# Per-stage norm and attention-head semaphore groups moved from a namespace helper to two small classes

A Trainium2 kernel in raw Bass, reviewed for correctness before it was run.

## The reference

~~~python
import jax, jax.numpy as jnp
from jax import lax
import numpy as np
D_MODEL = 1024
BATCH = 1
SEQ = 512
DEPTH = 2
N_MIXERS = 2
N_POOL_LAYERS = (DEPTH + N_MIXERS - 1) // N_MIXERS
N_MLA_LAYERS = DEPTH // N_MIXERS
EXPAND = 2
POOL_WIDTH = EXPAND * D_MODEL
POOL_WINDOWS = (2, 4, 8, 16)
N_POOL_GROUPS = len(POOL_WINDOWS)
POOL_GROUP = POOL_WIDTH // N_POOL_GROUPS
N_HEADS = 16
QK_NOPE_DIM = 128
QK_ROPE_DIM = 64
QK_HEAD_DIM = QK_NOPE_DIM + QK_ROPE_DIM
V_HEAD_DIM = 128
Q_LORA_RANK = 384
KV_LORA_RANK = 256
MLA_WIDTH = N_HEADS * V_HEAD_DIM
MLA_IN_WIDTH = Q_LORA_RANK + KV_LORA_RANK + QK_ROPE_DIM + MLA_WIDTH
ROPE_THETA = 10000.0
Q_BLOCK = 128
EPS = 1e-6
def rmsnorm(x, g):
    xf = x.astype(jnp.float32)
    inv = lax.rsqrt(jnp.mean(xf * xf, axis=-1, keepdims=True) + EPS)
    return (xf * inv).astype(x.dtype) * g
def causal_window_mean(u, w):
    S = u.shape[1]
    cs = jnp.cumsum(u.astype(jnp.float32), axis=1)
    shifted = jnp.pad(cs, ((0, 0), (w, 0), (0, 0)))[:, :S]
    count = jnp.minimum(jnp.arange(1, S + 1), w).astype(jnp.float32)
    return ((cs - shifted) / count[None, :, None]).astype(u.dtype)
def pool_layer(x, norm_g, w_in, w_group, scale, w_out):
    B, S, _ = x.shape
    h = rmsnorm(x, norm_g)
    uz = h @ w_in
    u, z = uz[..., :POOL_WIDTH], uz[..., POOL_WIDTH:]
    ug = u.reshape(B, S, N_POOL_GROUPS, POOL_GROUP)
    pooled = jnp.stack([causal_window_mean(ug[:, :, g], w)
                        for g, w in enumerate(POOL_WINDOWS)], axis=2) - ug
    mixed = jnp.einsum('bsgc,gcd->bsgd', pooled, w_group).reshape(B, S, POOL_WIDTH) * scale
    y = mixed * jax.nn.silu(z)
    return x + y @ w_out
def rope_tables(positions, dtype):
    inv_freq = 1.0 / (ROPE_THETA ** (jnp.arange(0, QK_ROPE_DIM, 2, dtype=jnp.float32) / QK_ROPE_DIM))
    ang = positions.astype(jnp.float32)[..., None] * inv_freq
    return jnp.cos(ang).astype(dtype), jnp.sin(ang).astype(dtype)
def apply_rope(t, cos, sin):
    half = QK_ROPE_DIM // 2
    t1, t2 = t[..., :half], t[..., half:]
    return jnp.concatenate([t1 * cos - t2 * sin, t2 * cos + t1 * sin], axis=-1)
def causal_mla_attention(q_nope, q_rope, k_nope, k_rope, v):
    B, S, H, _ = q_nope.shape
    nb = S // Q_BLOCK
    scale = QK_HEAD_DIM ** -0.5
    key_pos = jnp.arange(S)
    def to_blocks(t):
        return t.reshape(B, nb, Q_BLOCK, *t.shape[2:]).swapaxes(0, 1)
    def one_block(args):
        qn, qr, start = args
        s = (jnp.einsum('bqhd,bkhd->bhqk', qn, k_nope)
             + jnp.einsum('bqhr,bkr->bhqk', qr, k_rope)).astype(jnp.float32) * scale
        q_pos = start + jnp.arange(Q_BLOCK)
        mask = q_pos[:, None] >= key_pos[None, :]
        s = jnp.where(mask, s, jnp.finfo(jnp.float32).min)
        p = jax.nn.softmax(s, axis=-1).astype(v.dtype)
        return jnp.einsum('bhqk,bkhd->bqhd', p, v)
    starts = jnp.arange(nb, dtype=jnp.int32) * Q_BLOCK
    out = lax.map(one_block, (to_blocks(q_nope), to_blocks(q_rope), starts))
    return out.swapaxes(0, 1).reshape(B, S, H, V_HEAD_DIM)
def mla_layer(x, cos, sin, norm_g, w_in, q_norm_g, w_q_b, kv_norm_g, w_kv_b, w_out):
    B, S, _ = x.shape
    h = rmsnorm(x, norm_g)
    proj = h @ w_in
    o1 = Q_LORA_RANK
    o2 = o1 + KV_LORA_RANK
    o3 = o2 + QK_ROPE_DIM
    q_lat, kv_lat, k_rope, z = proj[..., :o1], proj[..., o1:o2], proj[..., o2:o3], proj[..., o3:]
    q = (rmsnorm(q_lat, q_norm_g) @ w_q_b).reshape(B, S, N_HEADS, QK_HEAD_DIM)
    q_nope, q_rope = q[..., :QK_NOPE_DIM], q[..., QK_NOPE_DIM:]
    kv = (rmsnorm(kv_lat, kv_norm_g) @ w_kv_b).reshape(B, S, N_HEADS, QK_NOPE_DIM + V_HEAD_DIM)
    k_nope, v = kv[..., :QK_NOPE_DIM], kv[..., QK_NOPE_DIM:]
    q_rope = apply_rope(q_rope, cos[:, :, None, :], sin[:, :, None, :])
    k_rope = apply_rope(k_rope, cos, sin)
    o = causal_mla_attention(q_nope, q_rope, k_nope, k_rope, v)
    y = o.reshape(B, S, MLA_WIDTH) * jax.nn.silu(z)
    return x + y @ w_out
def first_inputs(seed: int = 0) -> dict:
    key = jax.random.key(seed)
    ks = jax.random.split(key, 16)
    nrm = jax.random.normal
    Lp, Lm = N_POOL_LAYERS, N_MLA_LAYERS
    x = nrm(ks[0], (BATCH, SEQ, D_MODEL), jnp.float32)
    positions = jnp.broadcast_to(jnp.arange(SEQ, dtype=jnp.int32)[None, :], (BATCH, SEQ))
    return {
        "x": x,
        "positions": positions,
        "pool_norm": 1.0 + 0.02 * nrm(ks[1], (Lp, D_MODEL), jnp.float32),
        "pool_w_in": nrm(ks[2], (Lp, D_MODEL, 2 * POOL_WIDTH), jnp.float32) * D_MODEL ** -0.5,
        "pool_w_group": nrm(ks[3], (Lp, N_POOL_GROUPS, POOL_GROUP, POOL_GROUP), jnp.float32) * POOL_GROUP ** -0.5,
        "pool_scale": 1.0 + 0.02 * nrm(ks[4], (Lp, POOL_WIDTH), jnp.float32),
        "pool_w_out": nrm(ks[5], (Lp, POOL_WIDTH, D_MODEL), jnp.float32) * POOL_WIDTH ** -0.5,
        "mla_norm": 1.0 + 0.02 * nrm(ks[6], (Lm, D_MODEL), jnp.float32),
        "mla_w_in": nrm(ks[7], (Lm, D_MODEL, MLA_IN_WIDTH), jnp.float32) * D_MODEL ** -0.5,
        "mla_q_norm": 1.0 + 0.02 * nrm(ks[8], (Lm, Q_LORA_RANK), jnp.float32),
        "mla_w_q_b": nrm(ks[9], (Lm, Q_LORA_RANK, N_HEADS * QK_HEAD_DIM), jnp.float32) * Q_LORA_RANK ** -0.5,
        "mla_kv_norm": 1.0 + 0.02 * nrm(ks[10], (Lm, KV_LORA_RANK), jnp.float32),
        "mla_w_kv_b": nrm(ks[11], (Lm, KV_LORA_RANK, N_HEADS * (QK_NOPE_DIM + V_HEAD_DIM)), jnp.float32) * KV_LORA_RANK ** -0.5,
        "mla_w_out": nrm(ks[12], (Lm, MLA_WIDTH, D_MODEL), jnp.float32) * MLA_WIDTH ** -0.5,
        "final_norm": 1.0 + 0.02 * nrm(ks[13], (D_MODEL,), jnp.float32),
    }
def first_block(x, positions, pool_norm, pool_w_in, pool_w_group, pool_scale, pool_w_out,
              mla_norm, mla_w_in, mla_q_norm, mla_w_q_b, mla_kv_norm, mla_w_kv_b, mla_w_out,
              final_norm):
    cos, sin = rope_tables(positions, x.dtype)
    for i in range(DEPTH):
        j = i // N_MIXERS
        if i % N_MIXERS == 0:
            x = pool_layer(x, pool_norm[j], pool_w_in[j], pool_w_group[j], pool_scale[j], pool_w_out[j])
        else:
            x = mla_layer(x, cos, sin, mla_norm[j], mla_w_in[j], mla_q_norm[j], mla_w_q_b[j],
                          mla_kv_norm[j], mla_w_kv_b[j], mla_w_out[j])
    return rmsnorm(x, final_norm)
DEPTH_2 = 1
CHUNK = 64
SGU_CHUNK = 128
HEAD_DIM = 64
D_ATTN = D_MODEL // 2
N_ATTN_HEADS = D_ATTN // HEAD_DIM
D_SGU = D_MODEL // 2
SGU_GROUP_DIM = 64
N_SGU_GROUPS = D_SGU // SGU_GROUP_DIM
D_MIX = D_ATTN + D_SGU
D_IN = 3 * D_ATTN + N_ATTN_HEADS + 2 * D_SGU
D_FF = -(-8 * D_MODEL // (3 * 256)) * 256
def rms_norm(x, g):
    xf = x.astype(jnp.float32)
    y = xf * lax.rsqrt(jnp.mean(xf * xf, axis=-1, keepdims=True) + EPS)
    return (y * g.astype(jnp.float32)).astype(x.dtype)
def layer_norm(x, g, b):
    xf = x.astype(jnp.float32)
    mu = jnp.mean(xf, axis=-1, keepdims=True)
    xc = xf - mu
    y = xc * lax.rsqrt(jnp.mean(xc * xc, axis=-1, keepdims=True) + EPS)
    return (y * g.astype(jnp.float32) + b.astype(jnp.float32)).astype(x.dtype)
def forgetting_attention(q, k, v, log_f):
    B, S, H, Dh = q.shape
    nb = S // Q_BLOCK
    c_bhs = jnp.cumsum(log_f, axis=1).transpose(0, 2, 1)
    q_blocks = q.reshape(B, nb, Q_BLOCK, H, Dh).transpose(1, 0, 2, 3, 4)
    cq_blocks = c_bhs.reshape(B, H, nb, Q_BLOCK).transpose(2, 0, 1, 3)
    starts = jnp.arange(nb, dtype=jnp.int32) * Q_BLOCK
    key_pos = jnp.arange(S, dtype=jnp.int32)
    scale = Dh ** -0.5
    def one_block(args):
        qb, cqb, start = args
        s = jnp.einsum('bqhd,bkhd->bhqk', qb, k).astype(jnp.float32) * scale
        s = s + cqb[..., :, None] - c_bhs[..., None, :]
        q_pos = start + jnp.arange(Q_BLOCK, dtype=jnp.int32)
        causal = key_pos[None, :] <= q_pos[:, None]
        s = jnp.where(causal, s, -jnp.inf)
        p = jax.nn.softmax(s, axis=-1).astype(v.dtype)
        return jnp.einsum('bhqk,bkhd->bqhd', p, v)
    out = lax.map(one_block, (q_blocks, cq_blocks, starts))
    return out.transpose(1, 0, 2, 3, 4).reshape(B, S, H * Dh)
def spatial_gating(z, ln_g, ln_b, w_s, b_s):
    B, S, _ = z.shape
    zu, zv = jnp.split(z, 2, axis=-1)
    zv = layer_norm(zv, ln_g, ln_b)
    nc = S // SGU_CHUNK
    zv = zv.reshape(B, nc, SGU_CHUNK, N_SGU_GROUPS, SGU_GROUP_DIM)
    pos = jnp.arange(SGU_CHUNK, dtype=jnp.int32) // CHUNK
    mask = (pos[None, :] <= pos[:, None]).astype(w_s.dtype)
    w = w_s * mask[None]
    mixed = jnp.einsum('gij,bcjgd->bcigd', w, zv) + b_s.T[None, None, :, :, None]
    return zu * mixed.reshape(B, S, D_SGU)
def second_inputs(seed: int = 0) -> dict:
    key = jax.random.key(seed)
    ks = jax.random.split(key, 14)
    f32 = jnp.float32
    nrm = lambda k, shape, s: jax.random.normal(k, shape, f32) * s
    head_bias = jnp.linspace(1.0, 5.0, N_ATTN_HEADS, dtype=f32)
    return {
        'x': jax.random.normal(ks[0], (BATCH, SEQ, D_MODEL), f32),
        'mix_norm_g': 1.0 + nrm(ks[1], (DEPTH_2, D_MODEL), 0.05),
        'w_in': nrm(ks[2], (DEPTH_2, D_MODEL, D_IN), D_MODEL ** -0.5),
        'b_f': head_bias[None, :] + nrm(ks[3], (DEPTH_2, N_ATTN_HEADS), 0.1),
        'sgu_ln_g': 1.0 + nrm(ks[4], (DEPTH_2, D_SGU), 0.05),
        'sgu_ln_b': nrm(ks[5], (DEPTH_2, D_SGU), 0.02),
        'w_s': nrm(ks[6], (DEPTH_2, N_SGU_GROUPS, SGU_CHUNK, SGU_CHUNK), 0.5 * SGU_CHUNK ** -0.5),
        'b_s': 1.0 + nrm(ks[7], (DEPTH_2, N_SGU_GROUPS, SGU_CHUNK), 0.1),
        'out_norm_g': 1.0 + nrm(ks[8], (DEPTH_2, D_MIX), 0.05),
        'w_out': nrm(ks[9], (DEPTH_2, D_MIX, D_MODEL), D_MIX ** -0.5),
        'ffn_norm_g': 1.0 + nrm(ks[10], (DEPTH_2, D_MODEL), 0.05),
        'w_gate_up': nrm(ks[11], (DEPTH_2, D_MODEL, 2 * D_FF), D_MODEL ** -0.5),
        'w_down': nrm(ks[12], (DEPTH_2, D_FF, D_MODEL), D_FF ** -0.5),
        'final_norm_g': 1.0 + nrm(ks[13], (D_MODEL,), 0.05),
    }
def second_block(x, mix_norm_g, w_in, b_f, sgu_ln_g, sgu_ln_b, w_s, b_s, out_norm_g, w_out,
              ffn_norm_g, w_gate_up, w_down, final_norm_g):
    B, S, _ = x.shape
    for l in range(DEPTH_2):
        xn = rms_norm(x, mix_norm_g[l])
        h = xn @ w_in[l]
        q, k, v, f_logit, z = jnp.split(
            h, [D_ATTN, 2 * D_ATTN, 3 * D_ATTN, 3 * D_ATTN + N_ATTN_HEADS], axis=-1)
        q = q.reshape(B, S, N_ATTN_HEADS, HEAD_DIM)
        k = k.reshape(B, S, N_ATTN_HEADS, HEAD_DIM)
        v = v.reshape(B, S, N_ATTN_HEADS, HEAD_DIM)
        log_f = jax.nn.log_sigmoid(f_logit.astype(jnp.float32) + b_f[l].astype(jnp.float32))
        attn = forgetting_attention(q, k, v, log_f)
        sgu = spatial_gating(jax.nn.gelu(z, approximate=False),
                             sgu_ln_g[l], sgu_ln_b[l], w_s[l], b_s[l])
        merged = jnp.concatenate(
            [rms_norm(attn, out_norm_g[l, :D_ATTN]), rms_norm(sgu, out_norm_g[l, D_ATTN:])], axis=-1)
        x = x + merged @ w_out[l]
        xn = rms_norm(x, ffn_norm_g[l])
        gate, up = jnp.split(xn @ w_gate_up[l], 2, axis=-1)
        x = x + (jax.nn.silu(gate) * up) @ w_down[l]
    return rms_norm(x, final_norm_g)
def setup_inputs(seed=0):
    out = dict(first_inputs(seed))
    for name, value in second_inputs(seed + 1).items():
        if name != "x":
            out[name + "_2"] = value
    return out
def reference(
    x, positions, pool_norm, pool_w_in, pool_w_group, pool_scale, pool_w_out, mla_norm,
    mla_w_in, mla_q_norm, mla_w_q_b, mla_kv_norm, mla_w_kv_b, mla_w_out, final_norm,
    mix_norm_g_2, w_in_2, b_f_2, sgu_ln_g_2, sgu_ln_b_2, w_s_2, b_s_2, out_norm_g_2, w_out_2,
    ffn_norm_g_2, w_gate_up_2, w_down_2, final_norm_g_2,
):
    x = first_block(
        x, positions, pool_norm, pool_w_in, pool_w_group, pool_scale, pool_w_out, mla_norm,
        mla_w_in, mla_q_norm, mla_w_q_b, mla_kv_norm, mla_w_kv_b, mla_w_out, final_norm,
    )
    return second_block(
        x, mix_norm_g_2, w_in_2, b_f_2, sgu_ln_g_2, sgu_ln_b_2, w_s_2, b_s_2, out_norm_g_2,
        w_out_2, ffn_norm_g_2, w_gate_up_2, w_down_2, final_norm_g_2,
    )
_drawn_inputs = setup_inputs
def setup_inputs(seed=0):
    import zlib
    import numpy as np
    out = dict(_drawn_inputs(seed))
    spreads = {}
    factors = {'pool_norm': 3.101,
     'pool_scale': 4.881,
     'mla_norm': 8.0,
     'mla_q_norm': 8.0,
     'mla_kv_norm': 8.0,
     'sgu_ln_g_2': 5.489,
     'sgu_ln_b_2': 32.084}
    for name, (base, spread) in spreads.items():
        noise = np.random.default_rng([zlib.crc32(name.encode()), seed]).standard_normal(out[name].shape)
        drawn = base * np.exp(spread * noise) if base else spread * noise
        out[name] = __import__('jax').numpy.asarray(drawn.astype(out[name].dtype))
    for name, factor in factors.items():
        out[name] = (out[name] * factor).astype(out[name].dtype)
    return out
~~~

## The kernel before

This version passed the check below.

Parts that the change does not touch are left out, as marked.

~~~python
from contextlib import ExitStack
from types import SimpleNamespace
import numpy as np
import concourse.bass as bass
from concourse import mybir
P = 128
S = 512
NB = S // P
D = 1024
DC = D // P
POOL_W = 2048
WINDOWS = (2, 4, 8, 16)
PAD = max(WINDOWS)
PC = POOL_W // P
PG = PC // len(WINDOWS)
HEADS, NOPE, ROPE, VD = 16, 128, 64, 128
HALF = ROPE // 2
QC, KC = 384 // P, 256 // P
LC = QC + KC
MLA_SCALE = float(NOPE + ROPE) ** -0.5
GH = P // HALF
GROUPS = HEADS // GH
FOX_HEADS, FOX_D = 8, 64
FOX_PAIRS = FOX_HEADS // 2
D_ATTN = FOX_HEADS * FOX_D
SGU_G, SGU_D = 8, 64
D_SGU = SGU_G * SGU_D
AC = D_ATTN // P
SC = D_SGU // P
SGU_HALF = 64
FF = 2816
FC = FF // P
EPS = 1e-6
MASKED = -1e30
ROW = [P * b * (b + 1) // 2 for b in range(NB + 1)]
COLUMN = [sum(S - P * c for c in range(b)) for b in range(NB + 1)]
SCORE_BANK = (0, 0, 1, 2)
SCORE_AT = (0, P, 0, 0)
TWO_PI = 6.283185307179586
TWO_PI_PARTS = (6.28125, 0.0019340515136718750, 1.2556659146e-06)
ROUNDER = 12582912.0
COLUMN_SIZES = (("pool_norm", DC), ("pool_scale", PC), ("mla_norm", DC), ("q_norm", QC), ("kv_norm", KC),
                ("final_norm", DC), ("mix_norm", DC), ("out_norm", DC), ("ffn_norm", DC),
                ("final_norm_2", DC), ("b_s", SGU_G), ("inv_freq", 1), ("rope_sign", 1))
COLUMNS = {name: sum(n for _, n in COLUMN_SIZES[:i]) for i, (name, _) in enumerate(COLUMN_SIZES)}
N_COLUMNS = sum(n for _, n in COLUMN_SIZES)
TILE_SIZES = (("pool_u", PC), ("pool_z", PC), ("pool_group", PC * PG // 8), ("pool_out", PC), ("mla_in", LC + 2 + PC),
              ("heads", 5 * GROUPS), ("mla_out", PC), ("mix_qk", 8), ("mix_v", 4), ("mix_z", 8),
              ("mix_out", DC), ("ffn_up", 2 * FC), ("ffn_down", FC))
TILE = {name: sum(n for _, n in TILE_SIZES[:i]) for i, (name, _) in enumerate(TILE_SIZES)}
N_TILES = sum(n for _, n in TILE_SIZES)
RING = 4
RAW = 2
AHEAD = RING - 1
def sweep(engine, n, tail=0):
    turns = (n - tail) // RING
    for j in range(min(RING, n)):
        yield 0, j
    done = min(RING, n)
    if turns > 2:
        with engine.Fori(1, turns) as turn:
            for j in range(RING):
                yield turn, j
        done = turns * RING
    for unit in range(done, n):
        yield 0, unit
def starts(turn, j, n):
    return isinstance(turn, int) and j < n
def build(nc, x_in, stream, columns, counts_in, positions, rows_in, w_s, w_f, spill, out):
    f32, f32r, i32 = mybir.dt.float32, mybir.dt.float32r, mybir.dt.int32
    ACT = mybir.ActivationFunctionType
    ALU = mybir.AluOpType
    X = mybir.AxisListType.X
    ctx = ExitStack()
    with ctx:
        def sem(name):
            return ctx.enter_context(nc.semaphore(name))
        def sb(name, shape, dtype=f32):
            return ctx.enter_context(nc.sbuf_tensor(name, shape, dtype))
        def place(kib, name, shape, dtype=f32):
            with ExitStack() as s:
                if kib:
                    s.enter_context(nc.sbuf_tensor(f"below_{name}", [P, int(kib * 256)], f32))
                return s.enter_context(nc.sbuf_tensor(name, shape, dtype))
        def plain(ap):
            return ap.bitcast(f32)
        raw = sb("raw", [P, RAW, 1024])
        w_hi = sb("w_hi", [P, RING, 1024], f32r)
        w_lo = sb("w_lo", [P, RING, 1024], f32r)
        cols = sb("cols", [P, N_COLUMNS])
        counts = sb("counts", [P, PAD])
        gain12 = sb("gain12", [P, DC])
        ident = sb("ident", [P, P])
        ident_r = sb("ident_r", [P, P], f32r)
        mask = sb("mask", [P, P])
        mask_r = sb("mask_r", [P, P], f32r)
        upper = sb("upper", [P, P])
        ones = sb("ones", [P, P])
        inv = sb("inv", [P, S])
        mean_sq = sb("mean_sq", [P, S])
        peak = sb("peak", [P, 2, NB])
        neg_peak = sb("neg_peak", [P, 2, NB])
        row_sum = sb("row_sum", [P, 2, NB])
        inv_sum = sb("inv_sum", [P, 2, NB])
        inv_t = sb("inv_t", [P, NB])
        w_f_raw = sb("w_f_raw", [P, DC * FOX_HEADS])
        w_f_hi = sb("w_f_hi", [P, DC * FOX_HEADS], f32r)
        w_f_lo = sb("w_f_lo", [P, DC * FOX_HEADS], f32r)
        b_f = sb("b_f", [P, FOX_HEADS])
        gate = sb("gate", [P, NB, FOX_HEADS])
        gate_abs = sb("gate_abs", [P, NB, FOX_HEADS])
        log_f = sb("log_f", [P, NB, FOX_HEADS])
        stats = sb("stats", [P, NB, 6])
        moments = sb("moments", [P, NB, 2])
# ... lines 115 to 135 left out
        lat_sq, lat_sqsum = place(144, "lat_sq", [P, LC, S]), place(154, "lat_sqsum", [P, 2, S])
        v_hi, v_lo = (place(8 * i, f"v_{i}", [P, NB, S], f32r) for i in range(2))
        k_hi, k_lo = (place(76 + 8 * i, f"k_{i}", [P, GH, S], f32r) for i in range(2))
        q_hi, q_lo = (place(92 + 8 * i, f"q_{i}", [P, GH, S], f32r) for i in range(2))
        rope_q = place(108, "rope_q", [P, 2, GH, S], f32r)
        prob = place(124, "prob", [P, ROW[NB]])
        prob_t_hi, prob_t_lo = (place(129 + 5 * i, f"prob_t_{i}", [P, COLUMN[NB]], f32r) for i in range(2))
        turned_1, turned_2 = place(139, "turned_1", [P, S]), place(141, "turned_2", [P, S])
        rope_t = place(143, "rope_t", [P, S])
        turned_hi, turned_lo = (place(145 + 4 * i, f"turned_hl_{i}", [P, 2, S], f32r) for i in range(2))
        fq_hi, fq_lo = (place(16 + 8 * i, f"fq_{i}", [P, FOX_PAIRS, S], f32r) for i in range(2))
        fk_hi, fk_lo = (place(32 + 8 * i, f"fk_{i}", [P, FOX_PAIRS, S], f32r) for i in range(2))
        fv_hi, fv_lo = (place(48 + 8 * i, f"fv_{i}", [P, NB, D_ATTN], f32r) for i in range(2))
        decay_q = place(64, "decay_q", [P, 2, S], f32r)
        decay_k = place(68, "decay_k", [P, 2, S], f32r)
        ln_g, ln_b = place(72, "ln_g", [P, D_SGU]), place(74, "ln_b", [P, D_SGU])
        inv_1 = place(78, "inv_1", [P, S])
        zu, zv = place(80, "zu", [P, NB, D_SGU]), place(88, "zv", [P, NB, D_SGU])
        mix_xg_hi, mix_xg_lo = (place(96 + 16 * i, f"mix_xg_{i}", [P, DC, S], f32r) for i in range(2))
        mix_sq, mix_sqsum = place(128, "mix_sq", [P, 2, 2, S]), place(136, "mix_sqsum", [P, 2, S])
        ws_raw = place(140, "ws_raw", [P, SGU_G * P])
        zvn_hi, zvn_lo = (place(128 + 8 * i, f"zvn_{i}", [P, NB, D_SGU], f32r) for i in range(2))
        ws_hi, ws_lo = (place(144 + 4 * i, f"ws_{i}", [P, SGU_G * P], f32r) for i in range(2))
        qk_t = place(152, "qk_t", [P, 2, S])
        c_parts = place(128, "c_parts", [FOX_HEADS, 4, S], f32r)
        f_prob = place(96, "f_prob", [P, ROW[NB]])
        f_prob_t_hi, f_prob_t_lo = (place(101 + 5 * i, f"f_prob_t_{i}", [P, COLUMN[NB]], f32r) for i in range(2))
        attn = place(111, "attn", [P, NB, D_ATTN])
        junk = place(119, "junk", [P, S])
        merged_hi, merged_lo = (place(121 + 16 * i, f"merged_{i}", [P, DC, S], f32r) for i in range(2))
        ffn_xg_hi, ffn_xg_lo = (place(16 + 16 * i, f"ffn_xg_{i}", [P, DC, S], f32r) for i in range(2))
        ffn_sq, ffn_sqsum = place(48, "ffn_sq", [P, 2, S]), place(52, "ffn_sqsum", [P, S])
        act_hi, act_lo = (place(54 + 44 * i, f"act_{i}", [P, FC, S], f32r) for i in range(2))
        gated, up = place(142, "gated", [P, 2, S]), place(146, "up", [P, 2, S])
        fin_sq, fin_sqsum = place(16, "fin_sq", [P, 2, S]), place(20, "fin_sqsum", [P, S])
        bank = [ctx.enter_context(nc.psum_tensor(f"bank{b}", [P, S], f32)) for b in range(8)]
        MEAN_BANK = 7
        def col(name, k=0):
            at = COLUMNS[name] + k
            return cols[:, at:at + 1]
        tile_loaded = [sem(f"tile_loaded_{i}") for i in range(RAW)]
        tile_hi, tile_lo, tile_used = sem("tile_hi"), sem("tile_lo"), sem("tile_used")
        cols_in, small_in, ln_in = sem("cols_in"), sem("small_in"), sem("ln_in")
        patterns, made = sem("patterns"), sem("made")
        x_loaded = [sem(f"x_loaded_{i}") for i in range(4)]
        def events(owner, names):
            return SimpleNamespace(**{n: sem(f"{owner}_{n}") for n in names.split()})
        norm = {n: events(n, names + " squared summed mean prepared inv")
                for n, names in (("pool", "xg_hi xg_lo"), ("mla", "x_ready xg_hi xg_lo"), ("mix", "x_ready xg_hi xg_lo"),
                                 ("ffn", "x_ready xg_hi xg_lo"), ("final", "x_ready"))}
        steps = sem("dve_steps")
        asteps = sem("act_steps")
        in_evac, pooled_ready = sem("in_evac"), sem("pooled_ready")
        pooled_hi_done, pooled_lo_done = sem("pooled_hi_done"), sem("pooled_lo_done")
        z_silu = sem("z_silu")
        half_tile = sem("half_tile")
        y_ready = sem("y_ready")
        y_hi_done, y_lo_done = sem("y_hi_done"), sem("y_lo_done")
        Y_BEFORE = {"pool_out": 0, "mla_out": PC}
        bank_done = {n: sem(f"{n}_bank_done") for n in ("pool_out", "mla_out", "mix_out", "ffn_down")}
        pos_in, angle_ready, table_done = sem("pos_in"), sem("angle_ready"), sem("table_done")
        mla_evac, lat_squared, lat_summed = sem("mla_evac"), sem("lat_squared"), sem("lat_summed")
        lat_mean, lat_prepared, lat_inv = sem("lat_mean"), sem("lat_prepared"), sem("lat_inv")
        lat_ready, lat_hi_done, lat_lo_done = sem("lat_ready"), sem("lat_hi_done"), sem("lat_lo_done")
        rope_k_ready, rope_k_hi_done, rope_k_lo_done = sem("rope_k_ready"), sem("rope_k_hi_done"), sem("rope_k_lo_done")
        mz_silu = sem("mz_silu")
        x_spilled, x_back = sem("x_spilled"), sem("x_back")
        unit_done, unit_hi, unit_evac = sem("unit_done"), sem("unit_hi"), sem("unit_evac")
        turned, turned_hi_done, turned_lo_done, rope_q_in = sem("turned"), sem("turned_hi_done"), sem("turned_lo_done"), sem("rope_q_in")
        mla, fox = (events(n, "scores peaks exped transposed prob_t_hi prob_t_lo weighted out")
                    for n in ("mla_head", "fox_head"))
        probs = sem("mla_head_probs")
        qk_ready, qk_hi, qk_lo = sem("qk_ready"), sem("qk_hi"), sem("qk_lo")
        inv_t_sum, inv_t_ready = sem("inv_t_sum"), sem("inv_t_ready")
        token_summed, fv_hi_done, fv_lo_done = sem("token_summed"), sem("fv_hi_done"), sem("fv_lo_done")
        f_summed, gate_abs_ready, gate_log, log_f_ready = sem("f_summed"), sem("gate_abs_ready"), sem("gate_log"), sem("log_f_ready")
        c_summed, c_hi_done, c_ready, decay_in = sem("c_summed"), sem("c_hi_done"), sem("c_ready"), sem("decay_in")
        inv_both, decay_ones = sem("inv_both"), sem("decay_ones")
        z_gelu = sem("z_gelu")
        ln_prepared, ln_rstd, zvn_ready, zvn_hi_done, zvn_lo_done = (sem(n) for n in ("ln_prepared", "ln_rstd", "zvn_ready", "zvn_hi_done", "zvn_lo_done"))
        ws_in, ws_cut, ws_hi_done, ws_lo_done = sem("ws_in"), sem("ws_cut"), sem("ws_hi_done"), sem("ws_lo_done")
        sgu_mixed, sgu_gated = sem("sgu_mixed"), sem("sgu_gated")
        branch_squared, branch_prepared, branch_inv_done, branch_scaled = (sem(n) for n in ("branch_squared", "branch_prepared", "branch_inv_done", "branch_scaled"))
        branch_t, merged_hi_done, merged_lo_done = sem("branch_t"), sem("merged_hi_done"), sem("merged_lo_done")
        ffn_evac, gate_silu, act_ready, act_hi_done, act_lo_done = (sem(n) for n in ("ffn_evac", "gate_silu", "act_ready", "act_hi_done", "act_lo_done"))
        out_ready, stored = sem("out_ready"), sem("stored")
        UNITS = []
        for g in range(GROUPS):
            for j in range(GH):
                UNITS += [("k", g, j), ("q", g, j)]
                if j < 2:
                    UNITS += [("rope", g, j)]
            UNITS += [("v", g, b) for b in range(NB)]
        UNIT = {u: i for i, u in enumerate(UNITS)}
        def ends_tile(u):
            kind, g, j = u
            return kind == "rope" or (kind == "q" and j >= 2) or (kind == "v" and j == NB - 1)
        def unit_tile(u):
            kind, g, j = u
            return TILE["heads"] + 5 * g + (GH if kind == "v" else j)
        def wait_unit(engine, u):
            if ends_tile(u):
                engine.wait_ge(tile_used, unit_tile(u) + 1)
            else:
                engine.wait_ge(unit_done, sum(not ends_tile(o) for o in UNITS[:UNIT[u] + 1]))
        def hi_units(u):
            return sum(o[0] != "rope" for o in UNITS[:UNIT[u] + 1])
        block = ctx.enter_context(nc.Block())
        @block.sync
        def _(sp):
            for i in range(4):
                sp.dma_start(x[:, 2 * i:2 * i + 2, :], x_in[:, 2 * i:2 * i + 2, :]).then_inc(x_loaded[i], 16)
                if i == 0:
                    sp.dma_start(raw[:, 0, :], stream[0]).then_inc(tile_loaded[0], 16)
                if i == 3:
                    sp.dma_start(raw[:, 1, :], stream[1]).then_inc(tile_loaded[1], 16)
# ... lines 252 to 255 left out
        @block.gpsimd
        def _(pool):
            pool.memset(ident[:], 0.0).then_inc(patterns, 1)
            pool.memset(mask[:], 0.0).then_inc(patterns, 1)
            pool.memset(upper[:], 1.0).then_inc(patterns, 1)
            pool.wait_ge(patterns, 3)
            pool.affine_select(out=ident[:], in_=ident[:], compare_op=ALU.not_equal, fill=1.0, base=0,
                               pattern=[[-1, P]], channel_multiplier=1).then_inc(patterns, 1)
# ... lines 264 to 267 left out
            for turn, j in sweep(pool, N_TILES):
                pool.wait_ge(tile_hi, turn * RING + (j + 1))
                pool.tensor_tensor(w_lo[:, j % RING, :], raw[:, j % RAW, :], plain(w_hi[:, j % RING, :]),
                                   ALU.subtract).then_inc(tile_lo, 1)
        @block.scalar
        def _(act):
            own = [0]
            def settle(instruction):
                own[0] += 1
                instruction.then_inc(asteps, 1)
                act.wait_ge(asteps, own[0])
            def split_tile(stage, turn, j):
                t = TILE[stage] + j + AHEAD
                if isinstance(turn, int) and t >= N_TILES:
# ... lines 282 to 285 left out
                act.activation(w_hi[:, t % RING, :], raw[:, t % RAW, :], ACT.Copy).then_inc(tile_hi, 1)
            def norm_in(n, xg, sq, sqsum, gain, loaded=None):
                for k in range(DC):
                    if loaded:
                        act.wait_ge(loaded[k // 2], 16)
                    else:
                        act.wait_ge(n.x_ready, k + 1)
                    act.activation(xg[:, k, :], x[:, k, :], ACT.Copy, scale=gain(k)).then_inc(n.xg_hi, 1)
                    if k >= 3:
                        act.wait_ge(n.summed, k - 2)
                    act.activation(sq[:, k % 2, :] if k else sqsum[:], x[:, k, :], ACT.Square).then_inc(n.squared, 1)
            def norm_root(n):
                act.wait_ge(n.prepared, 1)
                act.activation(inv[:], mean_sq[:], ACT.Sqrt).then_inc(n.inv, 1)
            act.dma_start(cols[:], columns).then_inc(cols_in, 16)
            act.dma_start(counts[:], counts_in).then_inc(small_in, 16)
# ... lines 302 to 325 left out
            for n in range(PC * PG // 8):
                split_tile("pool_group", 0, n)
            def out_split(stage, ready, before):
                def chunk_hi(turn, k):
                    act.wait_ge(ready, turn * RING + (k + 1))
                    if not starts(turn, k, RING):
                        act.wait_ge(tile_used, turn * RING + (TILE[stage] + k - RING + 1))
                    index = turn * RING + k
                    act.activation(y_hi[:, k % RING, :], z[:, index, :], ACT.Copy).then_inc(y_hi_done, 1)
# ... lines 335 to 406 left out
            def exps(s, h, target, scale):
                for b in range(NB):
                    act.wait_ge(s.peaks, 3 * h + SCORE_BANK[b] + 1)
                    if b == 0 and h:
                        act.wait_ge(s.transposed, NB * h)
                    n = P * (b + 1)
                    act.activation(target[:, ROW[b]:ROW[b + 1]], bank[SCORE_BANK[b]][:, SCORE_AT[b]:SCORE_AT[b] + n],
                                   ACT.Exp, bias=neg_peak[:, h % 2, b:b + 1], scale=scale,
                                   accum_out=row_sum[:, h % 2, b:b + 1]).then_inc(s.exped, 1)
            def transposed_high(s, h, target):
                if h:
                    act.wait_ge(s.weighted, h)
                for b in range(NB):
                    act.wait_ge(s.transposed, NB * h + b + 1)
                    act.activation(target[:, COLUMN[b]:COLUMN[b + 1]], bank[3 + b % 2][:, 0:S - P * b],
                                   ACT.Copy).then_inc(s.prob_t_hi, 1)
            for j in range(GH):
                prepare(0, j)
# ... lines 425 to 442 left out
            def before_mla_out():
                act.wait_ge(mla.weighted, HEADS)
                act.dma_start(x[:], spill).then_inc(x_back, 16)
            out_split("mla_out", mla.out, before_mla_out)
# ... lines 447 to 449 left out
            for k in range(DC):
                act.wait_ge(n.x_ready, k + 1)
                act.activation(mix_xg_hi[:, k, :], x[:, k, :], ACT.Copy, scale=gain12[:, k:k + 1]).then_inc(n.xg_hi, 1)
                if k >= 3:
                    act.wait_ge(n.summed, 2 * (k - 2))
                act.activation(mix_sq[:, k % 2, 0, :] if k else mix_sqsum[:, 0, :], x[:, k, :], ACT.Square).then_inc(n.squared, 1)
                act.activation(mix_sq[:, k % 2, 1, :] if k else mix_sqsum[:, 1, :], x[:, k, :], ACT.Square,
                               scale=col("final_norm", k)).then_inc(n.squared, 1)
            act.wait_ge(n.summed, 2 * (DC - 1))
            act.dma_start(ws_raw[:], w_s).then_inc(ws_in, 16)
            for u in range(8):
                split_tile("mix_qk", 0, u)
                if u == 0:
                    act.wait_ge(n.prepared, 1)
                    act.activation(inv_1[:], mean_sq[:], ACT.Sqrt).then_inc(n.inv, 1)
                    act.wait_ge(n.prepared, 2)
                    act.activation(inv[:], mean_sq[:], ACT.Sqrt).then_inc(n.inv, 1)
                else:
                    act.wait_ge(qk_ready, u)
# ... lines 469 to 518 left out
            for i, source in enumerate((zu, attn)):
                if i == 0:
                    act.wait_ge(sgu_gated, SGU_G)
                else:
                    act.wait_ge(fox.out, FOX_HEADS)
                for b in range(NB):
                    if NB * i + b:
# ... lines 526 to 555 left out
            for k in range(DC):
                act.wait_ge(n.x_ready, k + 1)
                if k >= 3:
                    act.wait_ge(n.summed, k - 2)
                act.activation(fin_sq[:, k % 2, :] if k else fin_sqsum[:], x[:, k, :], ACT.Square).then_inc(n.squared, 1)
            norm_root(n)
            for k in range(DC):
# ... lines 563 to 567 left out
        def _(dve):
            own = [0]
            def settle(instruction):
                own[0] += 1
                instruction.then_inc(steps, 1)
                dve.wait_ge(steps, own[0])
            def norm_chunk(n, k, xg_hi, xg_lo, gain, pairs):
                dve.wait_ge(n.xg_hi, k + 1)
                dve.scalar_tensor_tensor(xg_lo[:, k, :], x[:, k, :], gain(k), plain(xg_hi[:, k, :]),
                                         ALU.mult, ALU.subtract).then_inc(n.xg_lo, 1)
                if k:
                    dve.wait_ge(n.squared, len(pairs) * (k + 1))
                    if k >= 2:
                        dve.wait_ge(n.summed, len(pairs) * (k - 1))
                    for total, square in pairs:
                        dve.tensor_tensor(total, total, square(k), ALU.add).then_inc(n.summed, 1)
            def norm_mean(n, b, source_scale=1.0 / D):
                dve.wait_ge(n.mean, 1)
                settle(dve.tensor_scalar(mean_sq[:], b[:], source_scale, EPS, ALU.mult, ALU.add))
                dve.reciprocal(mean_sq[:], mean_sq[:]).then_inc(n.prepared, 1)
            def take_bank(stage, n, k):
                if k < DC - 1:
                    dve.wait_ge(bank_done[stage], k + 1)
                else:
                    dve.wait_ge(tile_used, TILE[stage] + dict(TILE_SIZES)[stage])
                dve.tensor_tensor(x[:, k, :], bank[k][:], x[:, k, :], ALU.add).then_inc(n.x_ready, 1)
            def residual(stage, name, xg_hi, xg_lo, sq, sqsum, gain):
                n = norm[name]
                for k in range(DC + 1):
                    if k < DC:
                        take_bank(stage, n, k)
                    if k:
                        norm_chunk(n, k - 1, xg_hi, xg_lo, gain, [(sqsum[:], lambda c: sq[:, c % 2, :])])
            def out_low(stage):
                for turn, j in sweep(dve, PC):
                    dve.wait_ge(y_hi_done, turn * RING + (Y_BEFORE[stage] + j + 1))
                    index = turn * RING + j
                    dve.tensor_tensor(y_lo[:, j % RING, :], z[:, index, :], plain(y_hi[:, j % RING, :]),
# ... lines 606 to 639 left out
            for i in range(2):
                settle(dve.memset(u_pad[:, i, 0:PAD], 0.0))
            dve.wait_ge(n.inv, 1)
            def pooled_low(c):
                dve.wait_ge(pooled_hi_done, c + 1)
                dve.tensor_tensor(pooled_lo[:, c, :], pooled[:, c % 2, :], plain(pooled_hi[:, c, :]),
                                  ALU.subtract).then_inc(pooled_lo_done, 1)
            for c in range(PC):
                window = WINDOWS[c // PG]
                u = u_pad[:, c % 2, :]
                dve.wait_ge(tile_used, TILE["pool_u"] + c + 1)
                dve.tensor_tensor(u[:, PAD:], bank[c % 4][:], inv[:], ALU.mult).then_inc(in_evac, 1)
                dve.wait_ge(in_evac, c + 1)
                total, reach, spare = u, 1, (sum_a, sum_b)
# ... lines 654 to 667 left out
            for c in range(PC):
                dve.wait_ge(tile_used, TILE["pool_z"] + c + 1)
                dve.tensor_tensor(z[:, c, :], bank[c % 4][:], inv[:], ALU.mult).then_inc(in_evac, 1)
                if c < 2:
                    pooled_low(PC - 2 + c)
# ... lines 673 to 682 left out
            norm_mean(norm["mla"], bank[MEAN_BANK])
            dve.wait_ge(norm["mla"].inv, 1)
            for u in range(LC + 2 + PC):
                dve.wait_ge(tile_used, TILE["mla_in"] + u + 1)
                source = bank[u % 4][:]
                if u < LC:
                    dve.tensor_tensor(lat[:, u, :], source, inv[:], ALU.mult).then_inc(mla_evac, 1)
                elif u == LC:
                    dve.wait_ge(table_done, 2)
                    dve.tensor_tensor(rope_a[:], source, cos[:], ALU.mult).then_inc(mla_evac, 1)
                elif u == LC + 1:
                    dve.scalar_tensor_tensor(rope_b[:], source, col("rope_sign"), sin[:], ALU.mult, ALU.mult).then_inc(mla_evac, 1)
                    dve.wait_ge(mla_evac, LC + 2)
                    settle(dve.tensor_tensor(rope_a[:], rope_a[:], rope_b[:], ALU.add))
                    dve.tensor_tensor(rope_a[:], rope_a[:], inv[:], ALU.mult).then_inc(rope_k_ready, 1)
                    for i, (first, last) in enumerate(((0, QC), (QC, LC))):
                        dve.wait_ge(lat_squared, last)
# ... lines 700 to 706 left out
                else:
                    dve.tensor_tensor(z[:, u - LC - 2, :], source, inv[:], ALU.mult).then_inc(mla_evac, 1)
                if u == LC + 2:
                    for i, width in enumerate((QC * P, KC * P)):
# ... lines 711 to 746 left out
            def turned_low(g):
                for i, t in enumerate((turned_1, turned_2)):
                    dve.wait_ge(turned_hi_done, 2 * g + i + 1)
                    dve.tensor_tensor(turned_lo[:, i, :], t[:], plain(turned_hi[:, i, :]), ALU.subtract).then_inc(turned_lo_done, 1)
            def peaks(s, h, scale):
                for i, blocks in enumerate(((0, 1), (2,), (3,))):
                    dve.wait_ge(s.scores, 3 * h + i + 1)
                    for b in blocks:
                        t = dve.reduce_max(peak[:, h % 2, b:b + 1], bank[i][:, SCORE_AT[b]:SCORE_AT[b] + P * (b + 1)], X)
                    settle(t)
                    if h >= 2:
                        dve.wait_ge(s.exped, NB * (h - 1))
                    dve.tensor_scalar(neg_peak[:, h % 2, blocks[0]:blocks[-1] + 1], peak[:, h % 2, blocks[0]:blocks[-1] + 1],
                                      -scale, None, ALU.mult).then_inc(s.peaks, 1)
            def normalise(h):
                dve.wait_ge(mla.exped, NB * (h + 1))
                settle(dve.reciprocal(inv_sum[:, h % 2, :], row_sum[:, h % 2, :]))
                for b in range(NB):
                    dve.tensor_scalar(prob[:, ROW[b]:ROW[b + 1]], prob[:, ROW[b]:ROW[b + 1]], inv_sum[:, h % 2, b:b + 1],
                                      None, ALU.mult).then_inc(probs, 1)
            def transposed_low(s, h, hi, lo):
                for b in range(NB):
                    dve.wait_ge(s.prob_t_hi, NB * h + b + 1)
                    dve.tensor_tensor(lo[:, COLUMN[b]:COLUMN[b + 1]], bank[3 + b % 2][:, 0:S - P * b],
                                      plain(hi[:, COLUMN[b]:COLUMN[b + 1]]), ALU.subtract).then_inc(s.prob_t_lo, 1)
            def values_low(g):
                for b in range(NB):
# ... lines 774 to 784 left out
            for h in range(HEADS):
                g, j = h // GH + 1, h % GH
                transposed_low(mla, h, prob_t_hi, prob_t_lo)
                if h + 1 < HEADS:
                    peaks(mla, h + 1, MLA_SCALE)
                dve.wait_ge(mla.weighted, h + 1)
                dve.wait_ge(mz_silu, h + 1)
                dve.tensor_tensor(z[:, h, :], bank[5][:], z[:, h, :], ALU.mult).then_inc(mla.out, 1)
                if g < GROUPS:
                    unit_low(("k", g, j))
# ... lines 795 to 808 left out
            for k in range(DC + 1):
                if k < DC:
                    take_bank("mla_out", n, k)
                if k:
                    norm_chunk(n, k - 1, mix_xg_hi, mix_xg_lo, lambda c: gain12[:, c:c + 1], pairs)
            dve.wait_ge(n.mean, 1)
            settle(dve.tensor_scalar(mean_sq[:], bank[6][:], 1.0 / D, EPS, ALU.mult, ALU.add))
            dve.reciprocal(mean_sq[:], mean_sq[:]).then_inc(n.prepared, 1)
            dve.wait_ge(n.inv, 1)
            dve.wait_ge(n.mean, 2)
            settle(dve.tensor_tensor(mean_sq[:], bank[7][:], inv_1[:], ALU.mult))
            settle(dve.tensor_tensor(mean_sq[:], mean_sq[:], inv_1[:], ALU.mult))
            settle(dve.tensor_scalar(mean_sq[:], mean_sq[:], 1.0 / D, EPS, ALU.mult, ALU.add))
            dve.reciprocal(mean_sq[:], mean_sq[:]).then_inc(n.prepared, 1)
            dve.wait_ge(n.inv, 2)
            dve.tensor_tensor(inv[:], inv[:], inv_1[:], ALU.mult).then_inc(inv_both, 1)
            dve.wait_ge(inv_both, 1)
            def qk_low(u):
# ... lines 827 to 866 left out
            settle(dve.tensor_tensor(c_parts[:, 1, :], bank[6][0:FOX_HEADS, :], plain(c_parts[:, 0, :]), ALU.subtract))
            dve.tensor_scalar(c_parts[:, 2:4, :], plain(c_parts[:, 0:2, :]), -1.0, None, ALU.mult).then_inc(c_ready, 1)
            for b in range(NB):
                dve.wait_ge(z_gelu, NB + b + 1)
# ... lines 871 to 884 left out
            for h in range(FOX_HEADS):
                transposed_low(fox, h, f_prob_t_hi, f_prob_t_lo)
                if h + 1 < FOX_HEADS:
                    peaks(fox, h + 1, 1.0)
                dve.wait_ge(fox.exped, NB * (h + 1))
                settle(dve.reciprocal(inv_sum[:, h % 2, :], row_sum[:, h % 2, :]))
                dve.wait_ge(fox.weighted, h + 1)
                dve.tensor_tensor(attn[:, :, FOX_D * h:FOX_D * (h + 1)],
                                  bank[5][:, 0:NB * FOX_D].rearrange("p (b d) -> p b d", b=NB),
                                  inv_sum[:, h % 2, :].unsqueeze(2).to_broadcast([P, NB, FOX_D]), ALU.mult).then_inc(fox.out, 1)
                dve.wait_ge(sgu_mixed, h + 1)
                mine = zu[:, :, SGU_D * h:SGU_D * (h + 1)]
                dve.scalar_tensor_tensor(mine, bank[6 + h % 2][:, 0:NB * SGU_D].rearrange("p (b d) -> p b d", b=NB),
                                         col("b_s", h), mine, ALU.add, ALU.mult).then_inc(sgu_gated, 1)
            for i, source in enumerate((zu, attn)):
# ... lines 900 to 903 left out
                for b in range(NB):
                    dve.tensor_scalar(source[:, b, :], source[:, b, :], branch_inv[:, i, b:b + 1], None, ALU.mult).then_inc(branch_scaled, 1)
                for c in range(AC):
                    at = c + (AC if i == 0 else 0)
# ... lines 908 to 911 left out
            norm_mean(norm["ffn"], bank[MEAN_BANK])
            dve.wait_ge(norm["ffn"].inv, 1)
            def act_low(turn, n):
                index = turn * 2 + n
                dve.wait_ge(act_hi_done, index + 1)
                dve.tensor_tensor(act_lo[:, index, :], up[:, n % 2, :], plain(act_hi[:, index, :]), ALU.subtract).then_inc(act_lo_done, 1)
            for turn, j in sweep(dve, 2 * FC):
                dve.wait_ge(tile_used, turn * RING + (TILE["ffn_up"] + j + 1))
                n = j // 2
                if j % 2 == 0:
                    dve.tensor_tensor(gated[:, n % 2, :], bank[j % 4][:], inv[:], ALU.mult).then_inc(ffn_evac, 1)
                    if not starts(turn, j, 4):
                        act_low(turn, n - 2)
                else:
                    if not starts(turn, j, 4):
                        dve.wait_ge(act_lo_done, turn * 2 + (n - 1))
                    dve.tensor_tensor(up[:, n % 2, :], bank[j % 4][:], inv[:], ALU.mult).then_inc(ffn_evac, 1)
                    dve.wait_ge(ffn_evac, turn * RING + (j + 1))
                    dve.wait_ge(gate_silu, turn * 2 + (n + 1))
# ... lines 931 to 934 left out
            for k in range(DC):
                take_bank("ffn_down", n, k)
                if k:
                    dve.wait_ge(n.squared, k + 1)
                    if k >= 2:
                        dve.wait_ge(n.summed, k - 1)
                    dve.tensor_tensor(fin_sqsum[:], fin_sqsum[:], fin_sq[:, k % 2, :], ALU.add).then_inc(n.summed, 1)
            norm_mean(n, bank[0])
            dve.wait_ge(n.inv, 1)
            for k in range(DC):
                dve.scalar_tensor_tensor(x[:, k, :], x[:, k, :], col("final_norm_2", k), inv[:], ALU.mult, ALU.mult).then_inc(out_ready, 1)
        @block.tensor
        def _(pe):
# ... lines 948 to 953 left out
            def wait_tile(turn, t):
                pe.wait_ge(tile_lo, turn * RING + (t + 1))
            def projection(stage, turn, j, b, xg_hi, xg_lo, xg_lo_done=None):
                t = TILE[stage] + j
                wait_tile(turn, t)
# ... lines 959 to 962 left out
                last.then_inc(tile_used, 1)
            def mean(sem_in, value, total, b, sem_out):
                pe.wait_ge(sem_in, value)
                pe.matmul(b[:], ones[:], total, start=True, stop=True).then_inc(sem_out, 1)
            def out_product(stage, chunks, chunk_lo, lo_sem, lo_value, tail=1, free=()):
                for turn, j in sweep(pe, chunks, tail=tail):
                    t = TILE[stage] + j
# ... lines 970 to 973 left out
                    for n in range(DC):
# ... lines 975 to 978 left out
                        if final and n < DC - 1:
                            last.then_inc(bank_done[stage], 1)
                    last.then_inc(tile_used, 1)
            n = norm["pool"]
# ... lines 983 to 1041 left out
            def scores_mla(h):
# ... lines 1043 to 1046 left out
                for b in range(NB):
                    i, at, n = SCORE_BANK[b], SCORE_AT[b], P * (b + 1)
                    if h and b != 1:
                        pe.wait_ge(mla.exped, NB * (h - 1) + (2, 3, 4)[i])
                    target = bank[i][:, at:at + n]
                    a = slice(P * b, P * (b + 1))
# ... lines 1053 to 1218 left out
def kernel(x, positions, pool_norm, pool_w_in, pool_w_group, pool_scale, pool_w_out, mla_norm, mla_w_in,
# ... lines 1220 to 1285 left out
    columns = np.concatenate([as_columns(v) for v in (
        pool_norm, pool_scale, mla_norm, mla_q_norm, mla_kv_norm, final_norm, mix_norm, out_norm, ffn_norm,
        final_norm_2, b_s, np.tile(inv_freq, GH), sign)], axis=1)
    counts = np.tile((1.0 / np.arange(1, PAD + 1)).astype(np.float32), (P, 1))
    lines = np.tile(np.concatenate([b_f, ln_g, ln_b]), (P, 1))
    w_f = w_in[:, gates:gates + FOX_HEADS].reshape(DC, P, FOX_HEADS).transpose(1, 0, 2).reshape(P, -1)
    arrays = {
# ... lines 1293 to 1296 left out
        "positions_in": np.tile(positions, (P, 1)),
# ... lines 1298 to 1303 left out
    args = [nc.dram_tensor(k, v.shape, mybir.dt.from_np(v.dtype), kind="ExternalInput").ap() for k, v in arrays.items()]
    spill = nc.dram_tensor("spill", (P, DC, S), mybir.dt.float32, kind="Internal").ap()
    out = nc.dram_tensor("out", (P, DC, S), mybir.dt.float32, kind="ExternalOutput").ap()
# ... lines 1307 to 1310 left out
~~~

## The change

The kernel keeps one group of semaphores for each RMS-norm stage and one for each kind of attention head. The change replaces the string-splitting helper `events`, which built `SimpleNamespace` objects, with `NormSemaphores` and `HeadSemaphores`, whose fields are spelled out one by one. Stages that have no use for a semaphore hold `None` in that field, so no hardware semaphore is spent on it. The engine programs are meant to stay exactly as they were.

~~~diff
--- before.py
+++ after.py
@@ -1,6 +1,5 @@
 from contextlib import ExitStack
-from types import SimpleNamespace
 import numpy as np
 import concourse.bass as bass
 from concourse import mybir
 P = 128
@@ -65,8 +64,28 @@
     for unit in range(done, n):
         yield 0, unit
 def starts(turn, j, n):
     return isinstance(turn, int) and j < n
+class NormSemaphores:
+    def __init__(self, sem, stage):
+        self.x_ready = sem(f"{stage}_x_ready") if stage != "pool" else None
+        self.xg_hi = sem(f"{stage}_xg_hi") if stage != "final" else None
+        self.xg_lo = sem(f"{stage}_xg_lo") if stage != "final" else None
+        self.squared = sem(f"{stage}_squared")
+        self.summed = sem(f"{stage}_summed")
+        self.mean = sem(f"{stage}_mean")
+        self.prepared = sem(f"{stage}_prepared")
+        self.inv = sem(f"{stage}_inv")
+class HeadSemaphores:
+    def __init__(self, sem, kind):
+        self.scores = sem(f"{kind}_scores")
+        self.peaks = sem(f"{kind}_peaks")
+        self.exped = sem(f"{kind}_exped")
+        self.transposed = sem(f"{kind}_transposed")
+        self.prob_t_hi = sem(f"{kind}_prob_t_hi")
+        self.prob_t_lo = sem(f"{kind}_prob_t_lo")
+        self.weighted = sem(f"{kind}_weighted")
+        self.out = sem(f"{kind}_out")
 def build(nc, x_in, stream, columns, counts_in, positions, rows_in, w_s, w_f, spill, out):
     f32, f32r, i32 = mybir.dt.float32, mybir.dt.float32r, mybir.dt.int32
     ACT = mybir.ActivationFunctionType
     ALU = mybir.AluOpType
@@ -177,13 +196,9 @@
         tile_hi, tile_lo, tile_used = sem("tile_hi"), sem("tile_lo"), sem("tile_used")
         cols_in, small_in, ln_in = sem("cols_in"), sem("small_in"), sem("ln_in")
         patterns, made = sem("patterns"), sem("made")
         x_loaded = [sem(f"x_loaded_{i}") for i in range(4)]
-        def events(owner, names):
-            return SimpleNamespace(**{n: sem(f"{owner}_{n}") for n in names.split()})
-        norm = {n: events(n, names + " squared summed mean prepared inv")
-                for n, names in (("pool", "xg_hi xg_lo"), ("mla", "x_ready xg_hi xg_lo"), ("mix", "x_ready xg_hi xg_lo"),
-                                 ("ffn", "x_ready xg_hi xg_lo"), ("final", "x_ready"))}
+        norm = {n: NormSemaphores(sem, n) for n in ("pool", "mla", "mix", "ffn", "final")}
         steps = sem("dve_steps")
         asteps = sem("act_steps")
         in_evac, pooled_ready = sem("in_evac"), sem("pooled_ready")
         pooled_hi_done, pooled_lo_done = sem("pooled_hi_done"), sem("pooled_lo_done")
@@ -201,10 +216,9 @@
         mz_silu = sem("mz_silu")
         x_spilled, x_back = sem("x_spilled"), sem("x_back")
         unit_done, unit_hi, unit_evac = sem("unit_done"), sem("unit_hi"), sem("unit_evac")
         turned, turned_hi_done, turned_lo_done, rope_q_in = sem("turned"), sem("turned_hi_done"), sem("turned_lo_done"), sem("rope_q_in")
-        mla, fox = (events(n, "scores peaks exped transposed prob_t_hi prob_t_lo weighted out")
-                    for n in ("mla_head", "fox_head"))
+        mla, fox = HeadSemaphores(sem, "mla_head"), HeadSemaphores(sem, "fox_head")
         probs = sem("mla_head_probs")
         qk_ready, qk_hi, qk_lo = sem("qk_ready"), sem("qk_hi"), sem("qk_lo")
         inv_t_sum, inv_t_ready = sem("inv_t_sum"), sem("inv_t_ready")
         token_summed, fv_hi_done, fv_lo_done = sem("token_summed"), sem("fv_hi_done"), sem("fv_lo_done")
~~~

## The check

The check is the build for the chip, then a run in the instruction-level simulator with its race detector on. The run must end, and the outputs must be finite and agree with the reference within bounds. The ways it can end:

A. it passes
B. a data race: two accesses to the same memory (SBUF, PSUM or DRAM) that nothing orders, a PSUM bank conflict among them
C. a semaphore race: a wait that different increments can meet, or an increment or clear that is not ordered with a wait and can change what the wait sees
D. deadlock or hang: instructions wait on each other for ever, whether the build finds the cycle, the simulator stops, or the run times out
E. NaN or inf turns up in an output or on the way
F. wrong values: finite, but they differ from the reference by more than the check allows
G. a read of memory that was never written or still holds another tile's data, or an access out of bounds
H. the build refuses the kernel: no space, an operand or instruction that the hardware rules do not allow, or a check of the builder such as low-precision accumulation
I. the chip stops the program with an error

## The review, before the run

The change touches only how semaphore handles are created and held. No instruction, buffer, bank, shape or wait value is edited. The risk is therefore in handle identity: a missing semaphore, two fields sharing one, a different name, or a `None` reaching an engine call.

**Norm groups, created set.** The old helper made the listed names plus "squared summed mean prepared inv".
- pool: `xg_hi xg_lo` plus five gives 7. The new class skips only `x_ready` when `stage != "pool"` is false, so it also makes 7.
- mla, mix, ffn: `x_ready xg_hi xg_lo` plus five gives 8 each, before and after.
- final: `x_ready` plus five gives 6. The new class skips `xg_hi` and `xg_lo`, so it also makes 6.

The total is 37 on both sides.

**Head groups.** The old string lists scores, peaks, exped, transposed, prob_t_hi, prob_t_lo, weighted and out. `HeadSemaphores` has the same eight, each with its own `sem(...)` call, so there are 16 for `mla` and `fox`. The load on the semaphore budget is unchanged.

**Names and order.** Old names were `f"{owner}_{n}"`; new names are `f"{stage}_squared"` and so on, which give identical strings such as `mla_x_ready` and `fox_head_out`. Fields are assigned in the old string order, and stages are visited in the old order. Allocation order, and so any index given by order, is the same. No name newly collides: `probs = sem("mla_head_probs")` is not one of the eight fields.

**A crossed field.** Each attribute's text matches its semaphore's text: `self.summed` with `_summed`, `self.prepared` with `_prepared`, `self.prob_t_hi` with `_prob_t_hi`. None is swapped or assigned twice, so no wait can be met by another event's increments.

**`None` reaching an engine.** This is the place that deserves the least trust, because a missing attribute used to raise and a `None` fails later.
- Pool has no `x_ready`. In `norm_in`, `act.wait_ge(n.x_ready, k + 1)` stands in the `else` of `if loaded:`, and pool is the stage fed from `x_loaded`. Had pool reached that branch, the old namespace would have raised `AttributeError`, yet the old version passed.
- Final has no `xg_hi` or `xg_lo`. Its ACT loop uses `x_ready`, `summed` and `squared`. Its DVE loop does the add inline into `fin_sqsum` and does not call `norm_chunk`.

The same argument covers lines left out: any direct access to an absent field would have failed before. Only code that walks all the fields of a group would differ, and none is visible.

**Python scoping.** The classes stand at module level before `build`, and `sem` is passed in as an argument, so no closure is needed. `norm = {n: NormSemaphores(sem, n) for n in (...)}` keeps `n` inside the comprehension. The tuple assignment of `mla, fox` gives two separate objects. Both uses of `events` are replaced, and `SimpleNamespace` was used only inside it. The semaphore section is shown without a gap.

**Counts spot-checked through the handles.**
- `peaks` increments `s.peaks` three times a head; `exps` waits for `3 * h + SCORE_BANK[b] + 1`, at most 3h+3.
- `exped` gets four per head; `normalise` waits for `NB * (h + 1)`.
- mix `summed` gets two per chunk for chunks 1 to 7, which is 14; ACT waits for `2 * (DC - 1)`, also 14.
- mix `prepared` and `inv` reach 2, matching the waits for 1 and then 2.
- final `x_ready` gets eight from `take_bank`; ACT waits for at most 8.

**Races, memory, numerics.** Every ordering edge is the one that passed before. Buffer overlaps made by `place`, PSUM bank reuse, dtypes and the order of summation are all untouched. The instruction streams should be the same as before.

Chances: A 97%, B 0.4%, C 0.4%, D 0.5%, E 0.1%, F 0.3%, G 0.2%, H 1%, I 0.1%.

Forecast: A

## The result

The version passed the check.

## Why

The change alters how semaphore handles are made and named in Python. No engine call in the diff is touched, so the result rests on each handle being the same semaphore, with the same users, as in the version that passed before.

**The set is the same.** The removed helper created the listed names and then "squared summed mean prepared inv". That is 7 for pool, 8 each for mla, mix and ffn, and 6 for final: 37. `NormSemaphores` skips `x_ready` for pool and `xg_hi`, `xg_lo` for final, which also gives 37. `HeadSemaphores` makes 8 fields, twice.

The load on the budget is unchanged. The allocations printed add up to about 152, and the Trainium skill's main page gives 256 hardware semaphores per NeuronCore, of which some are reserved.

**Each field keeps its own event.** A field tied to the wrong event would be the dangerous slip. Take `self.summed = self.squared`. In `norm_in`, ACT at k = 3 runs `act.wait_ge(n.summed, k - 2)`, a wait for 1, before it writes `sq[:, 1, :]` again. The true first increment of `summed` is DVE's add of chunk 1. With the handles merged, ACT's own three squares would already have met the wait. In pool, where the only other wait is on the load of `x`, ACT could then overwrite the slot before DVE had read it; in the stages that go through `residual`, DVE issues that add before `take_bank` of chunk 3, so the wait for `x_ready` still covers the slot. Every assignment printed pairs an attribute with the matching name, so this does not happen.

**The two head groups stay separate.** `mla, fox = HeadSemaphores(sem, "mla_head"), HeadSemaphores(sem, "fox_head")` makes two objects. With one shared object, the MLA heads would leave `scores` at 3 × 16 = 48 or more, the value DVE's last wait needs. The first `dve.wait_ge(s.scores, 3 * h + i + 1)` for the second attention waits for 1, so it would pass before any of its scores existed.

**`None` is never used as a semaphore on the paths shown.** Pool, whose call is left out, must take the branch `act.wait_ge(loaded[k // 2], 16)`, since the other branch would have failed before. Final does its sum inline into `fin_sqsum` and does not call `norm_chunk`. The earlier pass covers left-out lines as well. The old namespace had no such attributes, so any direct access would have raised an error while the kernel was being built. An inverted condition such as `stage == "pool"` would have put `None` into `take_bank`'s `.then_inc(n.x_ready, 1)` for mla (not run).

**Nothing is left dangling.** Both uses of `events` are replaced. `sem` is passed as an argument, so the module-level classes need no closure. The check passed, so no executed line still needs the removed import.

The evidence does not include a comparison of the two instruction streams. That they are identical is inferred from the equal names and order of creation and from the unedited engine code. A pass also does not show that every wait is needed, only that the set of waits was enough in this run.

## On a chip

No chip run is shown; from the code, the change adds no question about a chip that the earlier version did not already raise. One such question is the Sqrt and Exp activations, since the Trainium skill's page "ScalarE: Activation LUTs" says these come from table approximations with loose error budgets, and nothing shown tells whether the simulator reproduces their error.

## The review in hindsight

The forecast was right. The deciding step was to count the semaphores per stage on both sides (7, 8, 8, 8, 6) and then to check that each attribute's text matches its semaphore's text. Together these rule out a missing event and a crossed event.

The second useful step was the argument about `None`: "any direct access to an absent field would have failed before". It uses the earlier pass to cover lines that are left out. The review also named its limit, code that walks all fields of a group.

Two smaller points are looser than they read. "The load on the semaphore budget is unchanged" is true, but the total, about 152, was not counted. The figure of two `summed` increments per mix chunk depends on `pairs`, whose definition is left out. The wait `2 * (DC - 1)` and the passing run support it, but the printed lines do not show it directly.

## What to carry to other kernels

When a refactor only regroups semaphore handles, count the handles per group before and after, and match each field to its event name; a crossed or shared handle can let a wait be met by another event's increments. Where absent fields become `None`, find every access for the groups that lack them, and use an earlier passing version that would have raised an error as evidence for direct accesses. Check that two groups used one after the other remain separate objects, because counts left by the first can satisfy the waits of the second.
